# A change to a kernel

A Trainium2 kernel in Tile. Each change is traced through the code before it is run; then its result is given, and at the end why.

## The inputs

From the reference program:

~~~python
D_MODEL = 1024
BATCH = 1
SEQ = 512
DEPTH = 1
D_MIX = D_MODEL
D_REC = D_MIX // 2
D_ATT = D_MIX - D_REC
N_LRU_BLOCKS = 8
LRU_BLOCK = D_REC // N_LRU_BLOCKS
LRU_C = 8.0
CONV_WIDTH = 4
HEAD_DIM = 64
N_HEADS = D_ATT // HEAD_DIM
DILATED_PATTERNS = ((128, 1), (512, 4), (2048, 16))
ROPE_THETA = 10000.0
NORM_EPS = 1e-6
NEG_INF = -1e30
D_IN_PROJ = 2 * D_REC + 4 * D_ATT
SPLIT_IDX = (D_REC, 2 * D_REC, 2 * D_REC + D_ATT, 2 * D_REC + 2 * D_ATT, 2 * D_REC + 3 * D_ATT)
DEPTH_2 = 2
GRID_W = 64
CTX_LEN = 256
Q_BLOCK = 128
EPS = 1e-6
N_MOD = 6
A_HEADS = D_MODEL // 256
A_VDIM = 2 * HEAD_DIM
B_HEADS = D_MODEL // 128
B_KV_HEADS = B_HEADS // 4
B_GROUP = B_HEADS // B_KV_HEADS
A_Q = A_HEADS * 2 * HEAD_DIM
A_K = A_HEADS * 2 * HEAD_DIM
A_V = A_HEADS * A_VDIM
B_Q = B_HEADS * HEAD_DIM
B_K = B_KV_HEADS * HEAD_DIM
B_V = B_KV_HEADS * HEAD_DIM
EVEN_SPLITS = [A_Q, A_Q + A_K, A_Q + A_K + A_V, A_Q + A_K + A_V + B_Q, A_Q + A_K + A_V + B_Q + B_K]
MLA_NOPE = 64
def setup_inputs(seed=0):
    out = dict(first_inputs(seed))
    for name, value in second_inputs(seed + 1).items():
        if name != "x":
            out[name + "_2"] = value
    return out
def setup_inputs(seed=0):
    import zlib
    import numpy as np
    out = dict(_drawn_inputs(seed))
    spreads = {}
    factors = {'conv_b': 4.05,
     'b_rg_a': 8.0,
     'b_rg_x': 8.0,
     'b_ada_2': 4.578,
     'norm_mix_2': 3.808,
     'a_qk_norm_2': 6.244,
     'diff_lambda_2': 4.528,
     'a_subln_2': 2.972,
     'b_qk_norm_2': 8.0,
     'mla_q_norm_2': 8.0,
     'mla_kv_norm_2': 5.1,
     'mla_qk_norm_2': 8.0}
    for name, (base, spread) in spreads.items():
        noise = np.random.default_rng([zlib.crc32(name.encode()), seed]).standard_normal(out[name].shape)
        drawn = base * np.exp(spread * noise) if base else spread * noise
        out[name] = __import__('jax').numpy.asarray(drawn.astype(out[name].dtype))
    for name, factor in factors.items():
        out[name] = (out[name] * factor).astype(out[name].dtype)
    return out
~~~

## The kernel

This version passes the check below. Parts that the changes do not touch are left out, as marked.

~~~python
import math
from functools import partial
import numpy as np
import concourse.bass as bass
from concourse import mybir
F32 = mybir.dt.float32
F32R = mybir.dt.float32r
BF16 = mybir.dt.bfloat16
I32 = mybir.dt.int32
U32 = mybir.dt.uint32
AF = mybir.ActivationFunctionType
OP = mybir.AluOpType
# ... lines 13 to 15 left out
D = 1024
S = 512
C = 256
EPS = 1e-6
# ... lines 20 to 26 left out
CONST = [("ident", 128), ("freq", 32)]
def offsets(table):
    at, out = 0, {}
# ... lines 30 to 33 left out
def constants():
    f = np.float32
    t = np.arange(S)
    parts = {"ident": np.eye(128, dtype=f)}
# ... lines 38 to 40 left out
    for rot in (64, 32):
# ... lines 42 to 47 left out
        for nm, a in (("cos", cs), ("sin", sn)):
            parts[f"{nm}{rot}"] = a.reshape(4, 128, rot).transpose(1, 0, 2).reshape(128, 4 * rot).astype(f)
    fr = f(10000.0) ** (-np.arange(32, dtype=f) / f(32))
    parts["freq"] = np.broadcast_to(fr, (128, 32)).astype(f)
    return {"consts": np.concatenate([parts[k] for k, _ in CONST], 1), "mask": parts["mask"],
# ... lines 53 to 58 left out
def arrange(i):
# ... lines 60 to 69 left out
    a = {"cols": np.concatenate([p[k] for k, _ in COLS], 1),
         "rows": np.concatenate([np.asarray(r[k]).reshape(1, -1) for k, _ in ROWS], 1),
         "pos": np.asarray(i["positions"]).reshape(4, 128).T,
         "x": np.asarray(i["x"])[0], "ctx": np.asarray(i["ctx_2"])[0]}
# ... lines 74 to 76 left out
    for k, groups in (("w_in", FIRST_GROUPS), ("w_in_even_2", EVEN_GROUPS), ("w_in_odd_2", [[(0, 416)]]),
                      ("w_q_up_2", [[(0, 1536)]]), ("w_kv_up_2", [[(0, 2048)]]),
                      ("w_out", [[(0, D)]]), ("w_out_even_2", [[(0, D)]]), ("w_out_odd_2", [[(0, D)]])):
        w = np.asarray(i[k])[0]
        w = w.reshape(-1, 128, w.shape[1])
        for g, cuts in enumerate(groups):
            p = np.concatenate([w[:, :, c:c + n] for c, n in cuts], 2)
            a[f"{k}_{g}"] = p.transpose(1, 0, 2)
# ... lines 85 to 103 left out
    live = [[0.5 / max(n, 1), 1.0 / max(n, 1), g] for g, n in streams]
# ... lines 105 to 120 left out
def take(gen, n):
    for _ in range(n):
# ... lines 123 to 125 left out
class Kernel:
    def __init__(self, tc, ins):
        self.tc, self.nc, self.I = tc, tc.nc, ins
        self.const = self.pool("const")
# ... lines 130 to 133 left out
    def pool(self, name, bufs=1, side="left", space=None):
        kw = {"side": side} if space is None else {"space": space}
        return self.tc.alloc_tile_pool(name=name, bufs=bufs, reuse_waits="pool" if space is DRAM else "tile", **kw)
    def open_psum(self, a, s, width=1024, p=1):
        self.psums = []
        for nm, n in (("psA", a), ("psS", s), ("psP", p)):
            if n:
                setattr(self, nm, self.pool(nm, n, space=PSUM))
                self.psums.append(getattr(self, nm))
        self.wide = width
    def pbank(self):
        return self.psP.tile([128, 512], F32, name="pbank")
# ... lines 146 to 149 left out
        return self.psA.tile([128, 512], F32, name="bank")
    def bank2(self):
        return self.psS.tile([128, self.wide], F32, name="bank2")
    def st(self, shape, dt=F32, tag="st", bufs=None):
        return self.small.tile(shape, dt, name=tag, tag=f"{tag}_{'x'.join(map(str, shape[1:]))}_{dt}", bufs=bufs)
    def setup(self):
        nc, I = self.nc, self.I
        self.cl, n = offsets(COLS)
        self.cols = self.const.tile([128, n], F32, name="cols")
        nc.sync.dma_start(out=self.cols, in_=I["cols"])
        self.co, n = offsets(CONST)
# ... lines 161 to 166 stand in the diff
    def col(self, name):
        a, b = self.cl[name]
        return self.cols[:, a:b]
    def rw(self, name):
        a, b = self.ro[name]
        return self.rows[:, a:b]
    def load_rows(self):
        self.ro, n = offsets(ROWS)
        self.rows = self.const.tile([128, n], F32, name="rows")
        self.bcast_row(self.rows, self.I["rows"], n)
    def bcast_row(self, dst, src_row, n):
        self.nc.sync.dma_start(out=dst, in_=bass.AP(tensor=src_row.tensor, offset=src_row.offset,
                                                    ap=[[0, dst.shape[0]], [1, n]]))
    def rsqrt(self, ssq, n, scale, eps=EPS, engine=None, tag="rs"):
        v = self.nc.vector
        e = engine or v
        tile = lambda nm, dt=F32, bufs=4: self.st([128, 16], dt, nm, bufs)[:, :n]
        h = tile(tag + "_h")
        v.tensor_scalar(h, ssq, -0.5 * scale, -0.5 * eps, op0=OP.mult, op1=OP.add)
        i = tile(tag + "_i", I32)
        v.tensor_scalar(i, h.bitcast(I32), 1, None, op0=OP.logical_shift_right)
        y = tile(tag + "_y", I32)
        v.tensor_scalar(y, i, -1.0, float(0x5F3759DF - (1 << 22) + (1 << 30)), op0=OP.mult, op1=OP.add)
        y = y.bitcast(F32)
        for _ in range(3):
            t = tile(tag + "_t")
            e.tensor_mul(t, y, y)
            e.tensor_mul(t, t, h)
            y2 = tile(tag + "_o", bufs=6)
# ... lines 196 to 201 stand in the diff
            self.nc.scalar.activation(out, ps, AF.Copy)
        else:
            self.nc.vector.tensor_copy(out, ps)
    def open_dense(self, nring, ering, nspl, espl, side="left"):
        self.ring = self.pool("ring", nring, side)
        self.spl = self.pool("split", nspl, side)
# ... lines 208 to 211 left out
    def split(self, hi, lo, w, engine=None):
        self.nc.scalar.activation(hi, w, AF.Copy)
        (engine or self.nc.gpsimd).tensor_sub(lo, w, hi)
    def group_(self, src):
# ... lines 216 to 218 left out
        def split():
            w, m = wait.pop(0)
            hi, lo = (self.spl.tile([128, self.espl], F32R, name=nm)[:, :m * n]
                      .rearrange("p (k n) -> p k n", n=n) for nm in ("hi", "lo"))
            self.split(hi, lo, w)
            out.extend((hi[:, j], lo[:, j]) for j in range(m))
        for a in range(0, k, pr):
# ... lines 226 to 230 left out
            if len(wait) == 2:
                split()
                yield
        while wait:
            split()
# ... lines 236 to 243 left out
    def resident_(self, src, pool, js, out, mod=8, raw=None):
        for j in js:
            i = j % mod
            n = D if raw else 512
            parts = []
            for c in range(0, D, n):
                w = (raw or pool).tile([128, n], F32, name="wo_raw", tag="xr", bufs=2)
                self.nc.sync.dma_start(out=w, in_=src[:, j, c:c + n])
                parts.append((slice(c, c + n), w))
            hi, lo = (pool.tile([128, D], F32R, name=f"wo_{nm}{i}", bufs=1) for nm in ("hi", "lo"))
            for c, w in parts:
                self.split(hi[:, c], lo[:, c], w)
            out[j] = hi, lo
# ... lines 257 to 259 left out
        t.matmul(ps, lhsT=lhs[0], rhs=rhs[0], start=start, stop=False)
        t.matmul(ps, lhsT=lhs[0], rhs=rhs[1], start=False, stop=False)
        t.matmul(ps, lhsT=lhs[1], rhs=rhs[0], start=False, stop=stop)
# ... lines 263 to 268 left out
    def ada(self, w, b, stat, nmod, nvec, pool, ring, banks, done, held=None, bufs=None):
# ... lines 270 to 272 left out
        def load(bk, k):
            for j, m in enumerate((2 * bk, 2 * bk + 1)):
                if m < nmod:
                    wt[j] = ring.tile([128, D], F32, name="wa", bufs=bufs)
                    nc.sync.dma_start(out=wt[j], in_=wv[:, k, m * D:(m + 1) * D])
# ... lines 278 to 280 left out
            rows = pool.tile([128, 512], F32, name="ada_rows", bufs=1)
# ... lines 282 to 304 left out
    def ada_cols(self, rows, n, dst, mods, nvec):
        nc = self.nc
        ps = self.bank().rearrange("p (s c) -> p s c", s=4)
        for s in range(4):
            nc.tensor.transpose(ps[:, s, :n], rows[:n, s * 128:(s + 1) * 128], self.ident[:n, :n])
        for m in range(nvec):
            for j in range(len(mods)):
                for h in range(2):
                    nc.vector.tensor_copy(dst[:, m, j, 4 * h:4 * h + 4], ps[:, :, 32 * (2 * j + h) + m])
    def ada_store(self, rows, mods, nvec, dst):
        for j in range(len(mods)):
            for h in range(2):
                t = 2 * j + h
                c0 = mods[j] * D + h * 512
                self.nc.gpsimd.dma_start(out=dst[:, c0:c0 + 512], in_=rows[32 * t:32 * t + nvec, :])
# ... lines 320 to 325 left out
    def ada2(self, i):
        nc, I = self.nc, self.I
        mod = self.const.tile([128, 2, 2, 8], F32, name=f"mod2_{i}")
        A = self.const.tile([128, 2, 8], F32, name=f"A2_{i}")
        rowd = self.dram.tile([2, 6 * D], F32, name=f"mrow{i}")
        def done(mods, rows):
            if mods[0]:
                self.ada_store(rows, mods, 2, rowd)
                return
            self.ada_cols(rows, 128, mod, mods, 2)
            for m in range(2):
                nc.vector.scalar_tensor_tensor(A[:, m], mod[:, m, 1, :], 1.0, self.col(f"norm_mix{i}"),
                                               op0=OP.add, op1=OP.mult)
# ... lines 339 to 371 stand in the diff
            self.nc.tensor.transpose(ps[:, (t - t0) * 128:(t - t0 + 1) * 128], nat(t), self.ident)
        return ps
    def stack_pair(self, S0, S1, nat, ntt, bank=None):
        a_, v = self.nc.scalar, self.nc.vector
        for t0 in range(0, ntt, 4)[::-1]:
# ... lines 377 to 392 left out
        for t0 in range(0, ntt, 4)[::-1]:
# ... lines 394 to 396 left out
    def stack_keys(self, kh, kl, nat, ntt, bank=None):
        for t0 in range(0, ntt, 4)[::-1]:
# ... lines 399 to 403 left out
    def scores(self, passes, q0, k0, k1):
        ps = self.bank2()
        for a in range(k0, k1, 512):
            b = min(k1, a + 512)
            for i, (qs, ks) in enumerate(passes):
                self.nc.tensor.matmul(ps[:, a - k0:b - k0], lhsT=qs[:, q0:q0 + 128], rhs=ks[:, a:b],
                                      start=i == 0, stop=i == len(passes) - 1)
        return ps[:, :k1 - k0]
    def softmax(self, ps, n, pool):
        nc = self.nc
        m = self.st([128, 1], tag="mx", bufs=8)
        nc.vector.tensor_reduce(m, ps, axis=AX, op=OP.max, negate=True)
        p = pool.tile([128, S + C], F32, name="p")[:, :n]
        den = self.st([128, 1], tag="den", bufs=8)
        nc.scalar.activation(p, ps, AF.Exp, bias=m, accum_out=den)
        r = self.st([128, 1], tag="rden", bufs=8)
        nc.vector.reciprocal(r, den)
        return p, den, r
    def transpose_keys(self, p, n, dst):
        for b in range(0, n, 512):
            e = min(n, b + 512)
            ps = self.bank()
            for a in range(b, e, 128):
                self.nc.tensor.transpose(ps[:, a - b:a - b + 128], p[:, a:a + 128], self.ident)
            self.evac(dst[:, b // 128:e // 128], ps[:, :e - b].rearrange("p (k c) -> p k c", c=128))
    def pv(self, pT, vfn, k0, nk):
        ps = self.bank()[:, :128]
        for i in range(nk):
            for b in range(2):
                self.nc.tensor.matmul(ps[64 * b:64 * b + 64], lhsT=vfn(k0 // 128 + i, b), rhs=pT[b][:, i],
                                      start=i == 0, stop=i == nk - 1)
        return ps
    def att_pair(self, pipe, passes, t, k0, k1, vfn, dst, pools):
        nc = self.nc
        n = k1 - k0
        p, pT, rs = [], [], []
        def first(b):
            a, _, r = self.softmax(self.scores(passes[b], t * 128, k0, k1), n, pools[0])
# ... lines 442 to 446 left out
        def third():
            ps = self.pv(pT, vfn, k0, n // 128)
            pr = self.bank()[:, :128]
            for b in range(2):
                nc.tensor.matmul(pr[64 * b:64 * b + 64], lhsT=rs[b].to_broadcast([128, 64]), rhs=self.ident,
                                 start=True, stop=True)
            rb = self.st([128, 128], tag="rb", bufs=2)
            nc.scalar.activation(rb, pr, AF.Copy)
            nc.vector.tensor_mul(dst, ps, rb)
        pipe.push(lambda: first(0), lambda: second(0), lambda: None)
        pipe.push(lambda: first(1), lambda: second(1), third)
    def first_rope_tables(self, pool):
# ... lines 459 to 470 left out
        v.tensor_scalar(kf, kf, magic, None, op0=OP.add)
        v.tensor_scalar(kf, kf, -magic, None, op0=OP.add)
        rem, e = 2 * math.pi, 5
        parts = []
        for _ in range(3):
# ... lines 476 to 480 left out
        for p in parts:
            v.scalar_tensor_tensor(ang, kf, -p, ang, op0=OP.mult, op1=OP.add)
# ... lines 483 to 490 left out
        nc.scalar.activation(cs[:, 1, :, 0, :], kf, AF.Sin, bias=half, scale=-1.0)
# ... lines 492 to 496 left out
    def softplus_neg(self, lam, pool):
# ... lines 498 to 502 left out
        nc.scalar.activation(t["e"], t["ab"], AF.Exp, scale=-1.0)
        v.tensor_scalar(t["s"], t["e"], 2.0, None, op0=OP.add)
        v.reciprocal(t["s"], t["s"])
# ... lines 506 to 508 left out
        for k in range(17, 0, -2):
            v.tensor_mul(t["acc"], t["acc"], t["s2"])
            v.tensor_scalar(t["acc"], t["acc"], 1.0 / k, None, op0=OP.add)
# ... lines 512 to 516 left out
    def first(self, xd):
        nc, I = self.nc, self.I
# ... lines 519 to 521 left out
        held = lambda: psM.tile([128, 512], F32, name="held")
# ... lines 523 to 526 left out
        A = keep.tile([128, 8], F32, name="A1")
# ... lines 528 to 531 left out
        aring = self.pool("aring", 2)
# ... lines 533 to 540 left out
        hi = proj.tile([128, 8, S], F32R, name="h_hi")
        lo = proj.tile([128, 8, S], F32R, name="h_lo")
# ... lines 543 to 557 left out
            r = self.tile_rstd(xt[:, t], xp.tile([128, D], BF16, name="junk", bufs=1))
# ... lines 559 to 577 left out
        hb = k2.tile([128, 2, 4], F32, name="hb")
# ... lines 579 to 582 left out
        for j, nm in enumerate(("w_rg_a", "w_rg_x")):
# ... lines 584 to 609 left out
        def lru(e, w):
# ... lines 611 to 616 left out
            y = scr.tile([128, S], F32, name="xc")
            v.tensor_scalar(y, xpad[:, 0:S], cw(0), self.col("conv_b")[:, e:e + 1], op0=OP.mult, op1=OP.add)
            for k in range(1, 4):
                v.scalar_tensor_tensor(y, xpad[:, k:k + S], cw(k), y, op0=OP.mult, op1=OP.add)
# ... lines 621 to 627 left out
            for j in range(2):
# ... lines 629 to 631 left out
                nc.scalar.activation(th[j], ps, AF.Tanh, scale=0.5, bias=hb[:, j, e:e + 1])
# ... lines 633 to 635 left out
            nc.scalar.activation(t2, a, AF.Tanh, scale=spc[:, 0, e:e + 1], bias=spc[:, 0, e:e + 1])
            nc.scalar.activation(a, a, AF.Exp, scale=spc[:, 1, e:e + 1], bias=spc[:, 1, e:e + 1])
            u = xpad[:, :S]
            nc.scalar.activation(u, t2, AF.Sqrt)
            yield
            v.scalar_tensor_tensor(gi, gi, 1.0, y, op0=OP.add, op1=OP.mult)
            v.scalar_tensor_tensor(t2, a, 1.0, t2, op0=OP.add, op1=OP.mult)
            v.tensor_scalar(t2, t2, -1.0, 1.0, op0=OP.mult, op1=OP.add)
            yield
            v.scalar_tensor_tensor(u, a, 1.0, u, op0=OP.add, op1=OP.mult)
            v.scalar_tensor_tensor(u, u, 0.5, gi, op0=OP.mult, op1=OP.mult)
            yield
            v.tensor_tensor_scan(a, t2, u, 0.0, op0=OP.mult, op1=OP.add)
# ... lines 649 to 652 left out
        def project(w):
            qk = scr.tile([128, 4, 256], F32, name="qk")
            vt = sc.tile([128, 4, 128], F32, name="vt", bufs=2)
            for t in range(4):
                ps = self.pbank()[:, :384]
                ts = slice(t * 128, t * 128 + 128)
                yield from self.natural_(ps, (hi[:, :, ts], lo[:, :, ts]), w, 0, 384)
# ... lines 660 to 677 left out
        def stacks(qk):
            qs = [stk.tile([128, S], F32R, name="qs") for _ in range(2)]
            ks = [stk.tile([128, S], F32R, name="kh") for _ in range(2)]
            kl = [stk.tile([128, S], F32R, name="kl") for _ in range(2)]
# ... lines 682 to 684 left out
        def attend(j, vt, sgb, qs, ks, kl):
            y = sc.tile([128, S], F32, name="yb", bufs=1)
            for t in range(4):
                n = (t + 1) * 128
                pT, ps_ = [], []
                def first(b, t=t, n=n, ps_=ps_):
# ... lines 691 to 696 left out
                    m = self.st([128, 1], tag="mx", bufs=8)
                    v.tensor_tensor_reduce(p[:, :n], ps[:, :n], mask[:, 384 - t * 128:512], -1.0, 3e38,
                                           OP.add, OP.min, m)
                    den = self.st([128, 1], tag="den", bufs=8)
                    nc.scalar.activation(p[:, :n], p[:, :n], AF.Exp, bias=m, scale=-1.0, accum_out=den)
                    r = self.st([128, 1], tag="rden", bufs=8)
                    v.reciprocal(r, den)
# ... lines 704 to 732 left out
        def mixed(t, part, tile):
            y2 = [tile([128, 4, 128], F32R, name=f"ysplit{i}", bufs=2) for i in range(2)]
            self.split(y2[0], y2[1], Y[:, 4 * part:4 * part + 4, t * 128:(t + 1) * 128], v)
# ... lines 736 to 744 left out
        def tail():
# ... lines 746 to 750 left out
            o["h"] = {m: hA.tile([128, 2, 8, 256], F32R, name=f"h{m}") for m in (2, 0)}
            mix = o["mix"] = hA.tile([128, 4, D], F32, name="mix", tag="h1")
            o["tq"] = self.pool("e_tab")
            W1 = o["W1"] = self.pool("f_wo")
            W = o["W"] = self.pool("f_mix")
# ... lines 756 to 766 stand in the diff
            gp = o["gp"] = W.tile([128, D], F32, name="gp")
            npost = W.tile([128, D], F32, name="xr", tag="xr", bufs=2)
            self.bcast_row(gp, grow[:, 2 * D:], D)
            self.bcast_row(npost, I["norm_post"], D)
            nc.gpsimd.tensor_mul(gp, gp, npost)
            yield
            ss = W.tile([128, 4], F32, name="ssa")
            v.tensor_reduce(ss, ssy[:, 0], axis=AX, op=OP.add)
            ry = self.rsqrt(ss, 4, 1.0 / 512)
            for t in range(4):
                for cc, ps in mixed(t, 0, W1.tile):
# ... lines 778 to 789 stand in the diff
        adas = chain(gen2((0,), stat2, ap, aring, held), ada1((1,), aring))
        cur["p"] = w
        drain(weave((dense(-1), 21), (take(adas, 10), 10)))
        for j in range(4):
            qk, vt, sgb = cur["a"]
# ... lines 795 to 801 left out
        raw = er.tile([128, 8, 384], F32, name="raw0")
        nc.sync.dma_start(out=raw, in_=I["w_in_even_2_0"])
        W, mix = o["W"], o["mix"]
        def mixer(t):
            x = W.tile([128, D], F32, name="xr", tag="xr", bufs=2)
# ... lines 807 to 818 stand in the diff
        steps = [mixer(t) for t in range(4)]
        for t in (0, 1):
            next(steps[t])
        for t in range(4):
            drain(steps[t])
# ... lines 824 to 831 stand in the diff
        self.close_psum()
        self.open_psum(2, 2, p=2)
        self.open_dense(2, 768, 4, 768)
        w = []
        for a in range(0, 8, 2):
            hi, lo = (self.spl.tile([128, self.espl], F32R, name=nm).rearrange("p (k n) -> p k n", k=2)
                      for nm in ("hi", "lo"))
            self.split(hi, lo, raw[:, a:a + 2], nc.vector if a % 4 else None)
            w += [(hi[:, j], lo[:, j]) for j in range(2)]
# ... lines 841 to 843 left out
    def load_grid(self, w, dst):
        self.nc.sync.dma_start(out=dst, in_=self.I[f"grid{w}"])
        self.grid = dst.rearrange("p (a t w) -> p a t w", a=2, t=4)
    def rope2_tables(self, pool, gain, w, scale, name):
        v = self.nc.vector
        g = pool.tile([128, w], F32, name=f"g_{name}")
        v.tensor_scalar(g, gain, scale, None, op0=OP.mult)
# ... lines 851 to 879 left out
    def head_ssq(self, ss, x, w, pool, engine=None, n=512):
# ... lines 881 to 883 left out
        self.nc.vector.tensor_reduce(ss, sq, axis=AX, op=OP.add)
    def even_tables(self, tq, tg):
# ... lines 886 to 888 left out
        tmp = tg.tile([128, 512], F32, name="junk")
# ... lines 890 to 893 left out
        v.tensor_reduce(le, pr, axis=AX, op=OP.add)
# ... lines 895 to 897 left out
        v.tensor_scalar(nlam, nlam, -LAM_INIT, None, op0=OP.add)
        self.load_grid(64, tg.tile([128, 512], F32, name="junk"))
# ... lines 900 to 903 left out
    def even(self, hT, w, mods, pools, tables, ahead):
        nc, I = self.nc, self.I
# ... lines 906 to 917 left out
        def project(g, w):
# ... lines 919 to 923 left out
            for t0 in (4, 0, 2):
                e = nc.gpsimd if g else v
                ss = pj.tile([128, 2, nh], F32, name=f"ss{nh}", bufs=3)
                for t in (t0, t0 + 1):
# ... lines 928 to 932 left out
                    self.head_ssq(ss[:, t - t0], x[:, t].rearrange("p (h w) -> p h w", w=64), 64, pj, e)
                    yield
                r = self.rsqrt(ss.rearrange("p t h -> p (t h)"), 2 * nh, 1.0 / 64, engine=e, tag="pr")
# ... lines 936 to 942 left out
        def tiles(tag, n):
            return [stk.tile([128, S + C], F32R, name=tag, bufs=6 if tag == "ks" else 4) for _ in range(n)]
        def attend_b(g, vt, kh, kl, qs, pair):
            for t in order:
                k0 = 0 if t < 4 else 512
                self.att_pair(pipe, [((qs[b], kh), (qs[b], kl)) for b in range(2)], t, k0, S + C,
# ... lines 949 to 951 left out
        def attend_a(h, vt, kh, kl, qs):
# ... lines 953 to 955 left out
            for t in order:
                k0 = 0 if t < 4 else 512
                n = S + C - k0
                p, dens, rs, wT = [], [], [], []
                def first(c, t=t, k0=k0, n=n, p=p, dens=dens, rs=rs):
                    a, den, r = self.softmax(self.scores([(qs[c], kh[c]), (qs[c], kl[c])], t * 128, k0, S + C), n, pp)
# ... lines 962 to 964 left out
                    if c == 1:
                        f = self.st([128, 1], tag="ratio")
                        v.scalar_tensor_tensor(f, dens[0], nlam, rs[1], op0=OP.mult, op1=OP.mult)
                        v.scalar_tensor_tensor(p[0], p[1], f, p[0], op0=OP.mult, op1=OP.add)
# ... lines 969 to 971 left out
                def third(t=t, k0=k0, n=n, rs=rs, wT=wT):
# ... lines 973 to 977 left out
                    junk = sc.tile([128, 128], BF16, name="junk", bufs=1)
# ... lines 979 to 1023 left out
        for g in range(6):
            vt, st = cur["vt"], cur["st"]
# ... lines 1026 to 1046 left out
    def out_start(self, i, wsrc, rowd, m, load_x, acc, order):
        nc, I = self.nc, self.I
# ... lines 1049 to 1053 left out
        def row(j, m, bufs=1):
# ... lines 1055 to 1057 left out
        def affine(m):
            g = op.tile([128, D], F32, name="h")
            self.bcast_row(g, I["norm_ffn_2"][i], D)
            shift, scale = row(1, m), row(2, m)
# ... lines 1062 to 1071 left out
        def project(t):
# ... lines 1073 to 1078 left out
            for h in range(2):
                hi, lo = (op.tile([128, 4, 128], F32R, name=f"y{nm}{h}", bufs=1) for nm in ("hi", "lo"))
# ... lines 1081 to 1094 left out
        def route(t):
# ... lines 1096 to 1100 left out
            shift, scale = cur["ab"]
            h = op.tile([128, D], F32, name="h")
            r = self.tile_rstd(x, h)
            v.scalar_tensor_tensor(h, x, r, scale, op0=OP.mult, op1=OP.mult)
# ... lines 1105 to 1110 left out
        def router(m, tt, h):
            hT = op.tile([128, 8, 128], F32, name="ffn_hT", bufs=1)
            for k0 in range(0, 8, 4):
                ps = self.pbank().rearrange("p (k c) -> p k c", k=4)
                for k in range(4):
                    nc.tensor.transpose(ps[:, k], h[:, (k0 + k) * 128:(k0 + k + 1) * 128], self.ident)
                nc.scalar.activation(hT[:, k0:k0 + 4], ps, AF.Copy) if k0 else v.tensor_copy(hT[:, k0:k0 + 4], ps)
# ... lines 1118 to 1123 left out
            mx = self.st([128, 1], tag="rmx")
            v.tensor_reduce(mx, pe, axis=AX, op=OP.max, negate=True)
            ex = op.tile([128, EXPERTS], F32, name="rex", bufs=2)
            den = self.st([128, 1], tag="rden2")
            nc.scalar.activation(ex, pe, AF.Exp, bias=mx, accum_out=den)
            v.reciprocal(den, den)
            v.tensor_scalar(ex, ex, den, None, op0=OP.mult)
            ps = pr[:EXPERTS, 128:256]
            nc.tensor.transpose(ps, ex, self.ident)
# ... lines 1133 to 1136 left out
    def out_and_route(self, i, keep, rowd, acc, order):
# ... lines 1138 to 1164 left out
        ps = self.bank().rearrange("p (a c) -> p a c", a=4)
        nc.tensor.transpose(ps[:64, 0, :48], idf, self.ident[:48, :48])
        nc.tensor.transpose(ps[:64, 1, :48], vals, self.ident[:48, :48])
# ... lines 1168 to 1171 left out
        R = {"H": H, "gx": gx, "sx": sx, "gt": gt, "acc": acc, "nv": nv}
        v.tensor_copy(gx[:64], ps[:64, 0, :16])
        if nv == 2:
            v.tensor_scalar(gx[64:96], ps[:32, 0, 32:48], float(S), None, op0=OP.add)
        v.tensor_copy(sx[:64], ps[:64, 0, :16])
        v.tensor_scalar(sx[64:], ps[:64, 0, :16], float(S), None, op0=OP.add)
# ... lines 1178 to 1180 left out
        for h in range(2):
            self.bcast_row(m5[64 * h:64 * h + 64], rowd[0:1, 5 * D + 512 * h:], 512)
        if nv == 2:
            cx, ct = R["cx"], R["ct"] = rp.tile([64, 16], I32, name="cx"), rp.tile([64, 16], F32, name="ct")
            v.tensor_copy(cx[:32], ps[:32, 0, 32:48])
            v.tensor_scalar(cx[32:], ps[:32, 0, 32:48], float(C), None, op0=OP.add)
            mc = R["mc5"] = rp.tile([64, 512], F32, name="mc5")
            for h in range(2):
                v.tensor_copy(ct[32 * h:32 * h + 32], ps[:32, 1, 32:48])
                self.bcast_row(mc[32 * h:32 * h + 32], rowd[1:2, 5 * D + 512 * h:], 512)
# ... lines 1191 to 1197 left out
        self.rings, self.slots, self.nload = [], {}, 0
# ... lines 1199 to 1201 left out
    def add_slots(self, *js):
        self.rings.append(self.pool(f"ring{self.layer}_{js[0]}", side="right"))
        self.slots.update((j, self.rings[-1]) for j in js)
    def slot(self, src, shape):
        j = self.nload % len(self.slots)
        self.nload += 1
        t = self.slots[j].tile([128, 2 * D], F32, name=f"we{j}")
# ... lines 1209 to 1215 left out
    def load_expert(self, w, k0):
        return self.slot(w.rearrange("(k p) n -> p k n", p=128)[:, k0:k0 + 2, :], (2, D))
# ... lines 1218 to 1220 left out
    def experts(self, i, R, after=None):
        nc, I = self.nc, self.I
        v = nc.vector
        ctx = R["nv"] == 2
        n = 96 if ctx else 64
        self.open_psum(4, 1, p=2)
        wk = self.pool(f"moe{i}", 2)
        def prep(e):
            X = wk.tile([n, D], F32, name="X")
            r = nc.gpsimd.indirect_dma_start(out=X, out_offset=None, in_=R["H"],
                                             in_offset=bass.IndirectOffsetOnAxis(ap=R["gx"][:, e:e + 1], axis=0))
            if e == 0:
                self.gather = r
            ps = self.bank2().rearrange("p (k c) -> p k c", c=128)
            for k in range(8):
                nc.tensor.transpose(ps[:, k, :n], X[:, k * 128:(k + 1) * 128], self.ident[:n, :n])
# ... lines 1237 to 1242 stand in the diff
            XT = (self.expert_ctx if ctx else self.expert_lat)(i, e, R, wk, XT, None if last else prep)
        wk.release()
        self.close_psum()
        if after is not None:
            t = [self.slot(after[:, k:k + 4], (4, after.shape[2])) for k in (0, 4)]
            self.close_experts(1)
            return t
    def expert_weights(self, i, e, k0):
        I = self.I
        return self.load_expert(I["w_exp_up_2"][i, e], k0), self.load_expert(I["w_exp_gate_2"][i, e], k0)
    def expert_down(self, i, e):
        return [self.load_expert(self.I["w_exp_down_2"][i, e], k0) for k0 in range(0, 8, 2)]
    def scatter(self, R, e, y, part):
        acc, idx = R["acc"][part], R[("sx", "cx")[part]]
        self.nc.gpsimd.indirect_dma_start(out=acc, in_=y, in_offset=None, compute_op=OP.add,
                                          out_offset=bass.IndirectOffsetOnAxis(ap=idx[:, e:e + 1], axis=0))
    def expert_lat(self, i, e, R, wk, XT, prep):
        nc, v = self.nc, self.nc.vector
        pg, pu = self.bank(), self.bank()
        for k0 in range(0, 8, 2):
            wu, wg = self.expert_weights(i, e, k0)
            for k in range(k0, k0 + 2):
                for ps, w in ((pg, wg), (pu, wu)):
                    for h in range(2):
                        nc.tensor.matmul(ps[64 * h:64 * h + 64], lhsT=XT[:, k], rhs=w[:, k - k0, 512 * h:512 * h + 512],
                                         start=k == 0, stop=k == 7)
        wd = self.expert_down(i, e)
        sg = wk.tile([128, 512], F32, name="sg")
        nc.scalar.activation(sg, pg, AF.Silu)
        v.tensor_mul(sg, sg, pu)
        ps = self.pbank().rearrange("p (a c) -> p a c", a=4)
        for j in range(4):
            nc.tensor.transpose(ps[:, j], sg[:, j * 128:(j + 1) * 128], self.ident)
        hT = wk.tile([128, 4, 128], F32, name="hT")
        nc.scalar.activation(hT, ps, AF.Copy)
        XTn = prep and prep(e + 1)
        py = self.pbank()
# ... lines 1280 to 1286 left out
        yl = wk.tile([128, 512], F32, name="yl")
        v.scalar_tensor_tensor(yl, py, R["gt"][:, e:e + 1], R["m5"], op0=OP.mult, op1=OP.mult)
        self.scatter(R, e, yl, 0)
        return XTn
    def expert_ctx(self, i, e, R, wk, XT, prep):
        nc, v = self.nc, self.nc.vector
        bg = [self.bank() for _ in range(3)]
        for k0 in range(0, 8, 2):
            wu, wg = self.expert_weights(i, e, k0)
            for k in range(k0, k0 + 2):
                for g in range(3):
                    for q in range(4):
                        w = ((wu, wg), (wg, wu))[g == 1][q // 2]
                        nc.tensor.matmul(bg[g][32 * q:32 * q + 32], lhsT=XT[:, k, 32 * g:32 * g + 32],
                                         rhs=w[:, k - k0, 512 * (q % 2):512 * (q % 2) + 512],
                                         start=k == 0, stop=k == 7)
        wd = self.expert_down(i, e)
        sg = wk.tile([128, 512], F32, name="sg")
        sc = wk.tile([64, 512], F32, name="sc")
# ... lines 1306 to 1312 left out
        ps = self.pbank().rearrange("p (a c) -> p a c", a=4)
        for j in range(4):
            nc.tensor.transpose(ps[:, j], sg[:, j * 128:(j + 1) * 128], self.ident)
        hT = wk.tile([128, 4, 128], F32, name="hT")
        nc.scalar.activation(hT, ps, AF.Copy)
        ps = self.bank().rearrange("p (a c) -> p a c", a=4)
        for j in range(4):
            nc.tensor.transpose(ps[:, j, :64], sc[:, j * 128:(j + 1) * 128], self.ident[:64, :64])
        hc = wk.tile([128, 4, 64], F32, name="hc")
        nc.scalar.activation(hc, ps[:, :, :64], AF.Copy)
        def latent():
# ... lines 1324 to 1333 left out
            yl = wk.tile([128, 512], F32, name="yl")
            v.scalar_tensor_tensor(yl, py, R["gt"][:, e:e + 1], R["m5"], op0=OP.mult, op1=OP.mult)
            self.scatter(R, e, yl, 0)
        def context():
# ... lines 1338 to 1345 left out
            yc = wk.tile([64, 512], F32, name="yc")
            nc.scalar.activation(yc, pz[64:], AF.Copy)
            v.tensor_add(yc, yc, pz[:64])
            v.scalar_tensor_tensor(yc, yc, R["ct"][:, e:e + 1], R["mc5"], op0=OP.mult, op1=OP.mult)
            self.scatter(R, e, yc, 1)
# ... lines 1351 to 1353 left out
    def odd(self, acc, AB, raw_w, mods, ahead):
        nc, I = self.nc, self.I
# ... lines 1356 to 1377 left out
        for k in range(0, 8, 2):
            hi, lo = (wi.tile([128, 2, 416], F32R, name=f"wi_{nm}{k}") for nm in ("hi", "lo"))
            self.split(hi, lo, raw_w[k // 4][:, k % 4:k % 4 + 2], nc.vector if k % 4 else None)
            w += [(hi[:, j], lo[:, j]) for j in range(2)]
        hp = self.pool("o_h", side="right")
        hi = hp.tile([128, 8, S + C], F32R, name="h_hi")
        lo = hp.tile([128, 8, S + C], F32R, name="h_lo")
        A, B = AB
        hb = self.pool("o_hb", side="right")
        cut = ((0, 256), (256, 384), (384, 416))
        def resident(dst, src):
            n = src.shape[2]
            step = 768 if n == 1536 else 512
            for k in range(src.shape[1]):
# ... lines 1392 to 1398 stand in the diff
                ps = self.pbank()[:, :416]
                ts = slice(t * 128, t * 128 + 128)
                drain(self.natural_(ps, (hi[:, :, ts], lo[:, :, ts]), w, 0, 416))
                nc.scalar.activation(raw[:, t], ps, AF.Copy)
                for j, (a, b) in enumerate(cut):
# ... lines 1404 to 1410 stand in the diff
                    v.tensor_scalar(raw[:, t, a:b], raw[:, t, a:b], r[:, u:u + 1], None, op0=OP.mult)
        def latent(t0):
            s = slice(t0 * 128, t0 * 128 + 256)
            for dst, c0, j, g in ((ckv, 256, 0, "kv_norm"), (cq, 0, 0, "q_norm"), (cq, 128, 1, "q_norm")):
                if dst is cq and t0 == 4:
                    continue
                ps = self.to_psum(lambda t: raw[:, t, c0:c0 + 128], t0, t0 + 2, 128, self.bank)
                gc = self.col(g)[:, j:j + 1]
                nc.scalar.activation(dst[0][:, j, s], ps, AF.Copy, scale=gc)
# ... lines 1420 to 1432 stand in the diff
        activate(2)
        latent(4)
        down(0)
        latent(0)
        down(2)
        latent(2)
        resident(wkv, I["w_kv_up_2_0"])
        hb.release()
# ... lines 1441 to 1469 left out
        ada = self.pool("o_ada")
# ... lines 1471 to 1475 left out
        def project_q(g):
# ... lines 1477 to 1479 left out
            for t0 in (0, 2):
                ss = pj.tile([128, 2, 2, 4], F32, name="qss", bufs=2)
                for t in (t0, t0 + 1):
# ... lines 1483 to 1488 left out
                    self.head_ssq(ss[:, t - t0, 0], qn[:, t], 64, pj, e)
                    self.head_ssq(ss[:, t - t0, 1], qr[:, t], 32, pj, e)
                    yield
                v.tensor_scalar(ss[:, :, 1], ss[:, :, 1], 2.0, None, op0=OP.mult)
                r = self.rsqrt(ss.rearrange("p t a h -> p (t a h)"), 16, 1.0 / 64, engine=nc.gpsimd, tag="pr")
# ... lines 1494 to 1501 left out
        def project_kv(pair):
# ... lines 1503 to 1505 left out
            for t0 in (4, 0, 2):
                ss = sc.tile([128, 2, 2], F32, name="kss", bufs=2)
                for t in (t0, t0 + 1):
# ... lines 1509 to 1514 left out
                    self.head_ssq(ss[:, t - t0], kn[:, t], 64, sc, n=128)
                    yield
                r = self.rsqrt(ss.rearrange("p t h -> p (t h)"), 4, 1.0 / 64, engine=nc.gpsimd, tag="pr").rearrange("p (t h) -> p t h", t=2)
# ... lines 1518 to 1565 left out
    def main(self, out):
        I, nc = self.I, self.nc
        self.load_rows()
        xd = self.dram.tile([S, D], F32, name="x1d")
        acc = (self.dram.tile([2 * S, 512], F32, name="xacc"), self.dram.tile([2 * C, 512], F32, name="cacc"))
        self.route = self.pool("route")
        rowd, rowd2, AB, gen3, state = self.first(xd)
# ... lines 1573 to 1577 left out
        R = self.out_and_route(0, self.keep, rowd, acc, order)
# ... lines 1579 to 1583 left out
        R = self.out_and_route(1, keep, rowd2, acc2, order)
# ... lines 1585 to 1608 left out
~~~

## The check

Each version is built for the chip and then run in the instruction-level simulator with its race detector on. The run must end, and the outputs must be finite and agree with the reference within bounds. A version can fail by a data race, a semaphore race, a deadlock, NaN or inf, wrong values, a read of memory that it has not written, or a refusal by the build. The simulator fills memory that was never written with NaN and refuses most reads of bytes that still belong to an earlier tile. Tile gives a tile its slot at its first write; tiles of one tag take their slots in the order in which the code first writes them, while other ready work may be reordered; a deadlock over slots is found when the kernel is built.

## Change 1, to the kernel above

~~~diff
--- before.py
+++ after.py
@@ -161,6 +161,8 @@
         self.cons = self.const.tile([128, n], F32, name="cons")
         nc.sync.dma_start(out=self.cons, in_=I["consts"])
         self.ident = self.cn("ident")
+        self.eps = self.const.tile([128, 1], F32, name="eps")
+        nc.vector.memset(self.eps, EPS)
     def cn(self, name):
         a, b = self.co[name]
         return self.cons[:, a:b]
@@ -196,6 +198,17 @@
             v.scalar_tensor_tensor(y2, t, 1.5, y, op0=OP.add, op1=OP.mult)
             y = y2
         return y
+    def rsqrt_root(self, ssq, n, scale):
+        v = self.nc.vector
+        x, y, t = (self.st([128, 16], F32, "rs_" + nm, 4)[:, :n] for nm in "htt")
+        o = self.st([128, 16], F32, "rs_o", 6)[:, :n]
+        self.nc.scalar.activation(y, ssq, AF.Sqrt, scale=scale, bias=self.eps)
+        v.tensor_scalar(x, ssq, -0.5 * scale, -0.5 * EPS, op0=OP.mult, op1=OP.add)
+        v.reciprocal(y, y)
+        v.tensor_mul(t, y, y)
+        v.tensor_mul(t, t, x)
+        v.scalar_tensor_tensor(o, t, 1.5, y, op0=OP.add, op1=OP.mult)
+        return o
     def evac(self, out, ps, act=4, of=6):
         self.ev += 1
         if self.ev % of < act:
@@ -339,33 +352,34 @@
         def steps(banks, stat, pool, ring, held=None):
             return self.ada(I["w_ada_2"][i], I["b_ada_2"][i], stat, 6, 2, pool, ring, banks, done, held, 2)
         return (A, mod[:, :, 0, :]), rowd, steps
-    def tile_rstd(self, x, junk):
+    def tile_rstd(self, x, junk, root=False):
         ssq = self.st([128, 1], tag="ssq")
         self.nc.scalar.activation(junk, x, AF.Square, accum_out=ssq)
-        return self.rsqrt(ssq, 1, 1.0 / D)
-    def normalise(self, xs, xn, junk):
+        return (self.rsqrt_root if root else self.rsqrt)(ssq, 1, 1.0 / D)
+    def normalise(self, xs, junk, dg, root, copies=None):
         nc = self.nc
         ssq = self.st([128, 2], tag="ssq")
         for j, x in enumerate(xs):
             nc.scalar.activation(junk, x, AF.Square, accum_out=ssq[:, j:j + 1])
-        r = self.rsqrt(ssq, 2, 1.0 / D)
+        r = (self.rsqrt_root if root else self.rsqrt)(ssq, 2, 1.0 / D)
         for j, x in enumerate(xs):
-            nc.vector.tensor_scalar(xn[j], x, r[:, j:j + 1], None, op0=OP.mult)
-    def build_hT(self, xn, A, B, hi, lo, pool):
+            a, b = (copies[j], x) if copies else (dg[:, j * 128:j * 128 + 128], self.ident)
+            nc.vector.tensor_scalar(a, b, r[:, j:j + 1], None, op0=OP.mult)
+        return (copies, [self.ident] * 2) if copies else (xs, [dg[:, :128], dg[:, 128:]])
+    def build_hT(self, xs, dg, A, B, hi, lo, pool):
         nc = self.nc
         for k0 in range(0, 8, 2):
             ps = self.bank().rearrange("p (k c) -> p k c", k=2)
             for j in range(2):
-                for t, x in enumerate(xn):
-                    nc.tensor.transpose(ps[:, j, t * 128:(t + 1) * 128],
-                                        x[:, (k0 + j) * 128:(k0 + j + 1) * 128], self.ident)
+                for t, x in enumerate(xs):
+                    nc.tensor.matmul(ps[:, j, t * 128:(t + 1) * 128], lhsT=x[:, (k0 + j) * 128:(k0 + j + 1) * 128],
+                                     rhs=dg[t], start=True, stop=True)
             f = pool.tile([128, 2, 256], F32, name="hfull", tag="hfull", bufs=2)
             for j in range(2):
                 k = k0 + j
                 nc.scalar.activation(hi[:, k], ps[:, j], AF.Identity, bias=B[:, k:k + 1], scale=A[:, k:k + 1])
-                nc.vector.tensor_scalar(f[:, j], ps[:, j], A[:, k:k + 1], B[:, k:k + 1], op0=OP.mult, op1=OP.add)
-            e = nc.vector if k0 == 4 else nc.gpsimd
-            e.tensor_sub(lo[:, k0:k0 + 2], f, hi[:, k0:k0 + 2])
+                nc.vector.scalar_tensor_tensor(f[:, j], ps[:, j], A[:, k:k + 1], hi[:, k], op0=OP.mult, op1=OP.subtract)
+                nc.scalar.activation(lo[:, k], f[:, j], AF.Identity, bias=B[:, k:k + 1])
     def to_psum(self, nat, t0, t1, w, bank=None):
         ps = (bank or self.pbank)()[:w, :(t1 - t0) * 128]
         for t in range(t0, t1):
@@ -756,11 +770,11 @@
             yield from self.resident_(I["w_out_0"], W1, range(4), wo, 4, W)
             xs = []
             for t in range(2):
-                x = W.tile([128, D], F32, name="xn", bufs=2)
+                x = W.tile([128, D], F32, name="xc", tag="xc", bufs=2)
                 nc.sync.dma_start(out=x, in_=I["ctx"][t * 128:(t + 1) * 128, :])
                 xs.append(x)
             yield
-            hidden(xs, xs, 2, 1)
+            hidden(xs, 2, 1, False)
             yield
             o["tab"] = self.even_tables(o["tq"], W)
             yield
@@ -778,12 +792,19 @@
                     nc.scalar.activation(mix[:, t, cc], ps, AF.Copy, scale=ry[:, t:t + 1])
                 yield
             yield from self.resident_(I["w_out_0"], W1, range(4, 8), wo, 4, W)
-        def hidden(xs, xn, u, m):
+        def hidden(xs, u, m, root):
             if u == 1:
                 o["h"][1] = o["hA"].tile([128, 2, 8, 256], F32R, name="h1", tag="h1")
             h = o["h"][u]
-            self.normalise(xs, xn, o["W"].tile([128, D], BF16, name="junk"))
-            self.build_hT(xn, AB[0][:, m], AB[1][:, m], h[:, 0], h[:, 1], o["W"])
+            W = o["W"]
+            junk = W.tile([128, D], BF16, name="junk")
+            if u == 1:
+                xs, dg = self.normalise(xs, junk, None, root,
+                                        [W.tile([128, D], F32, name="xn", tag="xc", bufs=2) for _ in range(2)])
+            else:
+                dg = W.tile([128, D], F32, name="xd", tag="xc" if root else "xr", bufs=2)[:, :256]
+                xs, dg = self.normalise(xs, junk, dg, root)
+            self.build_hT(xs, dg, AB[0][:, m], AB[1][:, m], h[:, 0], h[:, 1], o["W"])
         stat2 = self.stationary(self.col("c2"), 2, "stat2", ap)
         AB, rowd, gen2 = self.ada2(0)
         AB3, rowd3, gen3 = self.ada2(1)
@@ -807,12 +828,12 @@
             nc.sync.dma_start(out=x, in_=I["x"][t * 128:(t + 1) * 128, :])
             ss = self.st([128, 1], tag="ssb")
             v.tensor_reduce(ss, ssy[:, 1, t], axis=AX, op=OP.add)
-            ry = self.rsqrt(ss, 1, 1.0 / 512)
+            ry = self.rsqrt_root(ss, 1, 1.0 / 512)
             m = mix[:, t]
             for cc, ps in mixed(t, 1, o["W1"].tile):
                 v.scalar_tensor_tensor(m[:, cc], ps, ry, m[:, cc], op0=OP.mult, op1=OP.add)
             yield
-            r = self.tile_rstd(m, W.tile([128, D], BF16, name="junk"))
+            r = self.tile_rstd(m, W.tile([128, D], BF16, name="junk"), True)
             v.tensor_mul(m, m, o["gp"])
             v.scalar_tensor_tensor(m, m, r, x, op0=OP.mult, op1=OP.add)
             nc.gpsimd.dma_start(out=xd[t * 128:(t + 1) * 128, :], in_=m)
@@ -824,8 +845,7 @@
             if t < 2:
                 next(steps[t + 2])
         for t in (0, 2):
-            hidden([mix[:, t], mix[:, t + 1]], [W.tile([128, D], F32, name="xn", bufs=2) for _ in range(2)],
-                   t // 2, 0)
+            hidden([mix[:, t], mix[:, t + 1]], t // 2, 0, True)
         W.release()
         o["W1"].release()
         psM.release()
@@ -1237,6 +1257,9 @@
             XT = wk.tile([128, 8, n], F32, name="XT")
             v.tensor_copy(XT, ps[:, :, :n])
             return XT
+        wk.tile([128, 512], F32, name="yl")
+        if ctx:
+            wk.tile([64, 512], F32, name="yc")
         XT = prep(0)
         for e in range(EXPERTS):
             last = e + 1 == EXPERTS
@@ -1392,7 +1415,7 @@
                 for c in range(0, n, step):
                     r = sm.tile([128, 768], F32, name="w", bufs=2)[:, :step]
                     nc.sync.dma_start(out=r, in_=src[:, k, c:c + step])
-                    self.split(dst[0][:, k, c:c + step], dst[1][:, k, c:c + step], r)
+                    self.split(dst[0][:, k, c:c + step], dst[1][:, k, c:c + step], r, nc.vector if step == 512 else None)
         def down(t0):
             ss = sm.tile([128, 3, 2], F32, name="oss", bufs=3)
             for t in (t0, t0 + 1):
@@ -1404,7 +1427,7 @@
                     junk = sm.tile([128, 256], BF16, name="junk", bufs=1)
                     nc.scalar.activation(junk[:, :b - a], ps[:, a:b], AF.Square, scale=(b - a) ** -0.5,
                                          accum_out=ss[:, j, t - t0:t - t0 + 1])
-            r = self.rsqrt(ss.rearrange("p j t -> p (j t)"), 6, 1.0)
+            r = self.rsqrt_root(ss.rearrange("p j t -> p (j t)"), 6, 1.0)
             for j, (a, b) in enumerate(cut):
                 for t in (t0, t0 + 1):
                     u = 2 * j + t - t0
@@ -1420,13 +1443,14 @@
                 v.scalar_tensor_tensor(dst[1][:, j, s], ps, gc, dst[0][:, j, s], op0=OP.mult, op1=OP.subtract)
         def activate(t0):
             m, s = t0 // 4, slice(t0 * 128, t0 * 128 + 256)
-            self.build_hT(xs[t0], A[:, m], B[:, m], hi[:, :, s], lo[:, :, s], hb)
-        xs = {}
+            self.build_hT(xs[t0], dg[t0][1], A[:, m], B[:, m], hi[:, :, s], lo[:, :, s], hb)
+        xs, dg = {}, {}
         for t0 in (4, 0, 2):
             xs[t0] = [hb.tile([128, D], F32, name="x", bufs=6) for _ in range(2)]
             for t in range(2):
                 self.load_acc(xs[t0][t], *((acc[0], S, t0 + t) if t0 < 4 else (acc[1], C, t)))
-            self.normalise(xs[t0], xs[t0], hb.tile([128, D], BF16, name="junk", bufs=1))
+            dg[t0] = self.normalise(xs[t0], hb.tile([128, D], BF16, name="junk", bufs=1),
+                                     hb.tile([128, 256], F32, name="diag", bufs=3), True)
         activate(4)
         activate(0)
         down(4)
~~~

### Trace

1. Hunks in order.
 - `setup`: new const tile `eps` [128,1], memset on Vector.
 - `rsqrt_root`: ScalarE Sqrt, reciprocal, one Newton step; tags `rs_h`, `rs_t` twice, `rs_o`.
 - `tile_rstd`/`normalise`: a `root` switch; `normalise` writes diag(r) to `dg`, or scaled copies.
 - `build_hT`: transposes become matmuls with `rhs=dg[t]`; `lo` comes from a fused subtract and a ScalarE bias add.
 - `tail`: ctx tiles get tag `xc`, and `hidden` has a new signature.
 - `hidden`: tags `xc`/`xr` hold `xd` or the copies.
 - `mixer`: root variants. Later loop: no `xn` list.
 - `experts`: bare `tile()` calls for `yl` and `yc`.
 - `resident`: Vector subtracts when step is 512.
 - `down`: root variant. `activate`: tile `diag`, bufs=3, in `hb`.

2. `eps`. `nc.vector.memset(self.eps, EPS)` writes all 128 partitions in `setup`, and the Sqrt reads it as `bias=self.eps`. Every caller has 128 partitions (`ssq`, `ss`, `oss`). Tile draws the Vector to ScalarE dependency. The written bytes are the bytes read.

3. `rsqrt_root` slots. The generator over "htt" makes x on `rs_h`, y and t on `rs_t`. First writes on `rs_t`: y (Sqrt), then t (`tensor_mul(t, y, y)`), which is also the creation order. Two are live out of 4 slots. Does t need y's slot? No: calls use slots 0,1 then 2,3, and the fifth tile waits for the first call's y, whose last reader precedes it. `rs_o` takes one of 6 slots per call, against three in `rsqrt`, so held results are overtaken more slowly.

4. Arithmetic. y0 = 1/sqrt(scale·ssq + eps). x = -0.5(scale·ssq + eps). o = (x·y0² + 1.5)·y0, the correct Newton step. The Trainium skill's page on ScalarE gives a measured Sqrt error of at most 58 ULP on [1,2) and a loose 65536 ULP budget. Even 65536 ULP is about 0.8 % relative; a step squares it to about 1e-4, and 58 ULP leaves only fp32 rounding. The argument is at least 1e-6, so neither the root nor the reciprocal meets zero. Shapes: `down` passes [128,6] with y `[:, :6]`; all six `accum_out` columns come from 3 cuts × 2 tiles. The mixer passes [128,1].

5. Matmul operands. out = lhsT.T @ rhs with lhsT = x (128 tokens × 128 features) and rhs = diag(r): feature × token, each token column scaled by its r. That equals the old scaled transpose. For u == 1 the copies are already scaled and rhs is `self.ident`. Both operands are F32, as in the expert matmuls. Each bank is [128, 2, 256] fp32, 2048 bytes, filled by four 128-column matmuls with start=True. Does the second start spoil the first? Only the bits are cleared, not the data, and nothing accumulates afterwards, so all 512 columns stay valid.

6. The split. `hi` = round(A·ps+B). f = A·ps − hi, with in0 in PSUM and in1 in SBUF, so only one tensor comes from PSUM. `lo` = f + B = A·ps + B − hi. The error is of order 2^-24 of the larger term, which is harmless. f[:, j] is written before `activation(lo[:, k], f[:, j])` for j = 0 and 1; `lo[:, k]` is 256 wide and k runs 0..7, so all of `lo` is written. ScalarE and Vector both read the bank; Tile serialises a same-bank pair of different engines.

7. Slots in `hidden`, ctx call `hidden(xs, 2, 1, False)`. u = 2, so the else branch runs: `xd` has tag `xr`, bufs=2. The two ctx tiles occupy both `xc` slots. Would `xd` wait on them? No, it is on `xr`, whose earlier users (`wo_raw`) end with their splits. Those subtracts precede it and depend on nothing in `hidden`. `npost` on `xr` comes later and may wait for `xd`'s matmuls, which are free to finish.

8. Latent calls. t = 0: u = 0, root True, so `xd` has tag `xc`, the third tile, slot 0, once ctx x0's matmuls have finished. t = 2: u = 1, copies `xn` are the fourth and fifth `xc` tiles. The first takes slot 1, the second needs `xd` released, whose last readers are the u = 0 matmuls already emitted. Could a copy need a slot held by its own source? That would hang, but the sources here are `mix[:, 2]` and `mix[:, 3]` in pool hA. The mixer's `xr` tiles do not block either.

9. `mix` and `h1` share tag `h1`: 4·1024·4 = 16384 bytes and 2·8·256·4 = 16384 bytes. h1's first write is the `hi` activation of u = 1. mix's last readers are the u = 0 matmuls and the u = 1 copies' `tensor_scalar`. The u = 1 matmuls read the copies, not mix, so the release does not depend on h1. Without the copies this would be a cycle; `if u == 1` closes it. For u = 0 the target is `h0`, its own tag.

10. Odd layer. `x` bufs=6 for six tiles, `diag` bufs=3 for three; all live until `activate`. `normalise` returns (xs, list), so `dg[t0][1]` is the list of two [128,128] slices. The raw `xs[t0]` is no longer scaled in place, so r is applied once. Growth is 3·1024 = 3072 bytes in `hb`. The total cannot be formed, since several pools are in left-out lines; the remaining space risk rests there.

11. W space. Tag `xn` (2 × 4096) is replaced by `xc` (2 × 4096), and `xd` uses existing tags with the same [128, D] shape. No growth from these lines.

12. Bare `wk.tile(...)` in `experts`. No write follows on these objects, so they take no slot; the later `yl` [128,512] and `yc` [64,512] use the same tags and shapes. Nothing reads the unwritten objects. This can only change tag order inside `wk`. How the builder treats a tile with no accessor is not stated.

13. `resident`. `self.split(..., nc.vector if step == 512 else None)`: `wkv` has 2048 columns, step 512, Vector; `wq` has 1536 columns, step 768, GpSimd. Operands are all SBUF and start at partition 0. `tensor_sub(lo, w, hi)` is already done on Vector in other calls.

14. Weighing. No certain fault appears. The riskiest new access is the matmul reading unscaled `mix` while h1 shares its slot, and the u == 1 copies close it. Residual risks are the 3 KiB in `hb` and the accessor-less tiles. The forecast is that the version passes.

Verdict before the run: it passes the check (chance of passing: 84 in 100).

### Result

The version passed the check. It also gave the right result on a Trainium2 chip.

## Why change 1 passed

A near version deadlocked:

~~~text
DeadlockException: Deadlock detected!
Tile wa_3936 (needed by I-3937, InstDMACopy from kernel.py::290) is waiting for a slot of tag 'wa' (without tag= or offset=, a tile's tag is its name) of pool 'aring' (bufs=2); all of that tag's slots are held by wa_3842, wa_3844.
Tile ada_rows_5220 (needed by I-5221, InstMemset from kernel.py::295) is waiting for a slot of tag 'ada_rows' (without tag= or offset=, a tile's tag is its name) of pool 'ada' (bufs=1); all of that tag's slots are held by ada_rows_3836.
[cut]
~~~

From that version to this one (the hunks that bear on the fault; 2 others are left out):

~~~diff
--- before.py
+++ after.py
@@ -363,8 +363,8 @@
             nc.scalar.activation(junk, x, AF.Square, accum_out=ssq[:, j:j + 1])
         r = (self.rsqrt_root if root else self.rsqrt)(ssq, 2, 1.0 / D)
-        dg = dg.rearrange("p (t c) -> p t c", t=2)
-        for j in range(2):
-            nc.vector.tensor_scalar(dg[:, j], self.ident, r[:, j:j + 1], None, op0=OP.mult)
-        return dg
+        for j, x in enumerate(xs):
+            a, b = (copies[j], x) if copies else (dg[:, j * 128:j * 128 + 128], self.ident)
+            nc.vector.tensor_scalar(a, b, r[:, j:j + 1], None, op0=OP.mult)
+        return (copies, [self.ident] * 2) if copies else (xs, [dg[:, :128], dg[:, 128:]])
     def build_hT(self, xs, dg, A, B, hi, lo, pool):
         nc = self.nc
@@ -374,5 +374,5 @@
                 for t, x in enumerate(xs):
                     nc.tensor.matmul(ps[:, j, t * 128:(t + 1) * 128], lhsT=x[:, (k0 + j) * 128:(k0 + j + 1) * 128],
-                                     rhs=dg[:, t], start=True, stop=True)
+                                     rhs=dg[t], start=True, stop=True)
             f = pool.tile([128, 2, 256], F32, name="hfull", tag="hfull", bufs=2)
             for j in range(2):
@@ -797,6 +797,12 @@
                 o["h"][1] = o["hA"].tile([128, 2, 8, 256], F32R, name="h1", tag="h1")
             h = o["h"][u]
-            dg = self.normalise(xs, o["W"].tile([128, D], BF16, name="junk"),
-                                o["W"].tile([128, D], F32, name="xd", tag="xc" if root else "xr", bufs=2)[:, :256], root)
+            W = o["W"]
+            junk = W.tile([128, D], BF16, name="junk")
+            if u == 1:
+                xs, dg = self.normalise(xs, junk, None, root,
+                                        [W.tile([128, D], F32, name="xn", tag="xc", bufs=2) for _ in range(2)])
+            else:
+                dg = W.tile([128, D], F32, name="xd", tag="xc" if root else "xr", bufs=2)[:, :256]
+                xs, dg = self.normalise(xs, junk, dg, root)
             self.build_hT(xs, dg, AB[0][:, m], AB[1][:, m], h[:, 0], h[:, 1], o["W"])
         stat2 = self.stationary(self.col("c2"), 2, "stat2", ap)
~~~

The easiest place to break is the call for the last latent pair. `h1` and `mix` share tag `h1`, so `h1` gets its slot only when every reader of `mix` is finished. `build_hT` alternates: it fills a bank from `lhsT=x[...]`, then `hi` and `lo` are written, four times over. If `x` is `mix`, the first write of `h1` waits for matmuls of later trips. Those trips need banks whose release in turn waits for that write.

`if u == 1` breaks this. It gives `normalise` two `xn` copies, which it returns as the matmul operands, so the last Vector `tensor_scalar` on `mix` comes before any write of `h1`.

The near version built only the diagonal and kept the unscaled `xs` as `lhsT` for all values of `u`; in both latent calls that is `mix`. For `u == 1` that is the cycle. The printed lines of its message do not name `h1`: they name `wa_3936` waiting behind `wa_3842` and `wa_3844`, and `ada_rows_5220` behind `ada_rows_3836`. The printed lines do not show where these stand relative to the `u == 1` call; they are likely other work stuck with it, and the rest is cut. The other differing lines only change how operands are passed. The rules are slot at first write, from the check above, and release after all accessors, as Tile works.

The trace in hindsight. The forecast was right. Step 9 decided it: it named the cycle "without the copies" and the closing line; its 16384 bytes on both sides recount correctly. It did not say why the matmuls could not all run first (banks are limited), and it left out two `mix` readers, the Squares and the `xd` store, both harmless. That `hA` has one buffer, and that `bank()` has fewer than four slots at this point, is on left-out lines.

Step 3 is false in "calls use slots 0,1 then 2,3": `rsqrt` with its default tag writes three tiles of the same `rs_t` tag per call, so the starting slot varies; no cycle follows.

Step 12's claim of no slot was a guess. The result settles that the bare tiles are harmless here, and that step 10's 3072 bytes fit.

To carry over. When a transpose of a scaled copy becomes a matmul on the original, check whether the output shares a tag with that original while later trips of the same loop still read it.
